# A change to a kernel

A Trainium2 kernel in raw Bass. Each change is traced through the code before it is run; then its result is given, and at the end why.

## The inputs

From the reference program:

~~~python
D_MODEL = 1024
BATCH = 1
SEQ = 256
DEPTH = 2
PLE_DIM = 256
DIFF_HEADS = 8
DIFF_HEAD_DIM = 64
DIFF_V_DIM = 2 * DIFF_HEAD_DIM
MLA_HEADS = 8
MLA_Q_RANK = 384
MLA_KV_RANK = 256
MLA_NOPE_DIM = 64
MLA_ROPE_DIM = 32
MLA_V_DIM = 64
ROPE_THETA = 10000.0
REL_BUCKETS = 32
REL_MAX_DIST = 128
DENSE_FF = 2816
N_EXPERTS = 8
TOP_K = 2
EXPERT_FF = 3584
EXPERT_BLOCK = 128
Q_BLOCK = 128
EPS = 1e-5
DEEPNORM_ALPHA = (2.0 * DEPTH) ** 0.25
DEEPNORM_BETA = (8.0 * DEPTH) ** -0.25
N_DENSE = (DEPTH + 1) // 2
N_MOE = DEPTH // 2
DIFF_Q_COLS = DIFF_HEADS * 2 * DIFF_HEAD_DIM
DIFF_K_COLS = DIFF_HEADS * 2 * DIFF_HEAD_DIM
DIFF_V_COLS = DIFF_HEADS * DIFF_V_DIM
GATE_COLS = 2 * D_MODEL
IN_SIZES = (DIFF_Q_COLS, DIFF_K_COLS, DIFF_V_COLS, MLA_Q_RANK, MLA_KV_RANK, MLA_ROPE_DIM, GATE_COLS)
IN_SPLIT_IDX = [sum(IN_SIZES[:j + 1]) for j in range(len(IN_SIZES) - 1)]
IN_COLS = sum(IN_SIZES)
GRID_W = 64
EPS_2 = 1e-6
A_HEADS = 8
A_KV_HEADS = 2
A_HEAD_DIM = 64
A_BLOCK = 128
def setup_inputs(seed=0):
    out = dict(first_inputs(seed))
    for name, value in second_inputs(seed + 1).items():
        if name != "x":
            out[name + "_2"] = value
    return out
def setup_inputs(seed=0):
    import zlib
    import numpy as np
    out = dict(_drawn_inputs(seed))
    spreads = {}
    factors = {'b_gate': 4.847,
     'diff_subln_g': 3.43,
     'mla_q_norm_g': 4.995,
     'mla_kv_norm_g': 7.088,
     'q_norm_g_2': 8.0,
     'k_norm_g_2': 8.0}
    for name, (base, spread) in spreads.items():
        noise = np.random.default_rng([zlib.crc32(name.encode()), seed]).standard_normal(out[name].shape)
        drawn = base * np.exp(spread * noise) if base else spread * noise
        out[name] = jnp.asarray(drawn.astype(out[name].dtype))
    for name, factor in factors.items():
        out[name] = (out[name] * factor).astype(out[name].dtype)
    return out
~~~

## The kernel

This version passes the check below. Parts that the changes do not touch are left out, as marked.

~~~python
import math
from contextlib import ExitStack
from dataclasses import dataclass
import concourse.bass as bass
from concourse import mybir
from concourse.alu_op_type import AluOpType as ALU
F32 = mybir.dt.float32
F32R = mybir.dt.float32r
I32 = mybir.dt.int32
I16 = mybir.dt.int16
ACT = mybir.ActivationFunctionType
AX = mybir.AxisListType
# ... lines 13 to 18 left out
ALL = slice(None)
# ... lines 20 to 37 left out
    def up(self, name, *keys, by=1):
        if name not in self.sems:
            self.sems[name] = self.new(name)
        self.n[name] = self.n.get(name, 0) + by
        for key in keys:
            self.found[key] = (self.sems[name], self.n[name])
        return self.sems[name], by
    def at(self, *key):
        if self.known is None:
            return None, 0
        return self.known[key]
    def counted(self):
        self.known, self.found, self.n = self.found, {}, {}
class Memory:
# ... lines 52 to 56 left out
        self.ps = [ctx.enter_context(nc.psum_tensor(f"ps{i}", [128, 1024], F32)) for i in range(4)]
# ... lines 58 to 62 left out
        self.ident = t("ident", [128, 128])
# ... lines 64 to 73 left out
    def first(self, t, hl, c):
# ... lines 75 to 77 left out
        with ExitStack() as c0:
            self.oa, self.ob = t("oa", [128, 2, 1024], F32, c0), t("ob", [128, 2, 512], F32, c0)
            of = self.oa[:, :, :].rearrange("p a b -> p (a b)")
# ... lines 81 to 190 left out
        self.S = [t(f"S{k}", [128, 2, 4, 64], F32, c) for k in range(2)]
        self.u, self.dwT, self.qdT = two("u", [128, 512]), two("wT", [128, 4, 128]), two("qdT", [128, 4, 128])
        self.R, self.W, self.Q = two("R", [128, 8, 128]), two("W", [128, 2, 512]), two("Q", [128, 512])
        self.E = [r[:, 0:4, :].rearrange("p a b -> p (a b)") for r in self.R]
        self.A = [[self.gm[:, 1, d, :] for d in range(2)], two("A", [128, 512])]
        self.qkT = [[t(f"qkT{tt}{d}", [128, 512], F32, c) for d in range(2)] for tt in range(2)]
        self.kd = two("kd", [128, 512])
        self.zs = t("zs", [128, 2, 512], F32, c)
class Gemm:
    def __init__(self, stage, x, W, form, kt, n0, w, needs=()):
# ... lines 201 to 206 left out
class Plan:
# ... lines 208 to 217 left out
        for step in self.order:
# ... lines 219 to 228 left out
    def mixer(self, i):
        a, m = self.a, self.m
        W = a["w_in"][i]
        xt = [("xT", "x0", 4)] if i == 0 else [("xT", "f0", 1)]
        job = []
        for nm, n0 in (("q", 0), ("k", 1024)):
# ... lines 235 to 325 left out
    def moe(self):
        a, m, o = self.a, self.m, self.order
        for ex in range(8):
            W1, W3, W2 = a["expert_w1"][0, ex], a["expert_w3"][0, ex], a["expert_w2"][0, ex]
# ... lines 330 to 348 left out
    def mixer2(self, l):
        a, m, o = self.a, self.m, self.order
        W = a["w_in_2"][l]
# ... lines 352 to 357 left out
        bd = self.gemm(("bd2", l), "conv", m.xT, W, "a", 8, 2304, 32, xt)
# ... lines 359 to 366 left out
        gs, gt, gp = ([(nm, l, hp) for hp in range(4)] for nm in ("gs", "gt", "gp"))
# ... lines 368 to 384 left out
    def delta(self, l, fill):
# ... lines 386 to 391 left out
        for step in range(2):
            K = [(l, step, d) for d in range(2)]
            o += [("t0",) + k for k in K]
            for k in range(1, 6):
                scan = step == 1 and k < 3
                o += [("lq", k) + c for c in K]
                if scan:
                    o += [("s1", l, 0, k - 1)]
                if k in (3, 4):
                    o += [("kd",) + K[k - 3]]
                if k == 5:
                    o += [("dr",) + c for c in K]
# ... lines 404 to 410 stand in the diff
        for n in range(2):
            o += [("s1", l, 1, n), ("s2", l, 1, n)]
        o += [("dend", l), fill[2], ("odT", l)] + fill[3:]
# ... lines 414 to 426 left out
class Engine:
    def __init__(self, k, e):
        self.e, self.p, self.m, self.a, self.c = e, k.plan, k.m, k.a, k.counts
        self.at = k.counts.at
        self.prev, self.next_unit, self.tiles = None, 0, 2
    def up(self, name, *keys):
        sem, by = self.c.up(name, *keys)
        self.prev = (sem, self.c.n[name])
        return sem, by
# ... lines 436 to 441 stand in the diff
        order, j = self.p.order, 0
        while j < len(order):
            if order[j][0] == "begin":
# ... lines 445 to 481 left out
class Tensor(Engine):
# ... lines 483 to 490 left out
    def fill(self, key, *free):
        while self.n % 4 in self.open:
            self.n += 1
        s = self.n % 4
        self.n += 1
        for f in self.free[s]:
            self.e.wait_ge(*self.at(*f))
        self.free[s] = free
        self.p.slot[key] = s
        return self.m.ps[s]
    def do(self, step):
        what, a = step[0], step[1:]
# ... lines 503 to 582 left out
        elif what in ("dd", "de", "kq", "gram", "qkT", "t0", "lq", "lu", "du", "s1", "s2"):
            self.delta(what, *a)
        elif what == "odT":
            self.e.wait_ge(*self.at("odn", a[0]))
            ps, src = self.fill(("odT",) + a, ("odT",) + a), self.m.odn[:, :, :, :].rearrange("p y h n -> p y (h n)")
# ... lines 588 to 603 left out
        ps, (xh, xl) = self.psum(*g), G.x
# ... lines 605 to 632 left out
        ps = self.psum(*g)
# ... lines 634 to 665 left out
        ps = self.fill(key, key)
# ... lines 667 to 680 left out
        ps = self.fill(("xT", tag, t), ("xT", tag, t))
# ... lines 682 to 685 left out
        ps = self.fill(key, key)
# ... lines 687 to 692 left out
        e, m, key = self.e, self.m, ("far", i)
        ps = self.fill(key, ("bias", i))
# ... lines 695 to 707 left out
        e, m, ps = self.e, self.m, self.psum("far", i)
# ... lines 709 to 727 left out
        ps = self.fill(("ms", i, hp), ("ms", i, hp))
# ... lines 729 to 737 left out
        ps = self.fill(key, key)
# ... lines 739 to 745 left out
        ps = self.fill(("mp", i, hp), ("ob", i, hp))
# ... lines 747 to 759 left out
        ps = self.fill(("ds", i, h), ("ds", i, h))
# ... lines 761 to 768 left out
        ps = self.fill(("dv", i, h), ("oa", i, h))
# ... lines 770 to 776 left out
        ps = self.psum("dv", i, h)
# ... lines 778 to 783 left out
        ins = e.matmul(ps[:, 512:640], m.wT[:, b, 256:384], v(0), start=True, stop=True)
# ... lines 785 to 788 left out
        ps = self.fill(("pos",), ("cnt",))
# ... lines 790 to 795 left out
        ins = e.matmul(ps[0:1, 16:24], m.tri[:, 1, 0:1], m.mask[:, 1, :], start=False, stop=True)
# ... lines 797 to 802 left out
        for half in range(2):
# ... lines 804 to 814 left out
        ps = self.fill(("turn", ex), ("selgT", ex))
# ... lines 816 to 822 left out
        ps = self.fill(("ac", ex, cb), ("hTe", ex, cb))
# ... lines 824 to 831 left out
        ps = self.fill(("sc", ex, cb), ("y", ex, cb))
# ... lines 833 to 841 left out
        key = ("ctr", l, j)
        ps = self.fill(key, key)
# ... lines 844 to 851 left out
        ps = self.fill(("gTq", l), ("gTq", l))
# ... lines 853 to 858 left out
        ps = self.fill(("gTk", l), ("gTk", l))
# ... lines 860 to 868 left out
        ps = self.fill(("gs", l, hp), ("gs", l, hp))
# ... lines 870 to 875 left out
    def grid_values(self, l, hp):
        e, m, b = self.e, self.m, hp % 2
        ps = self.fill(("gp", l, hp), ("ob2", l, hp))
# ... lines 879 to 886 left out
        ins.then_inc(*self.up("mm_grid", ("full", "gp", l, hp)))
    def delta(self, what, *a):
        if what in ("dd", "de", "kq", "gram", "qkT"):
# ... lines 890 to 894 left out
    def delta_front(self, what, l, t=0, d=0):
        e, m = self.e, self.m
        key = (what, l, t, d) if what in ("de", "qkT") else (what, l, t) if what != "dd" else (what, l)
        if what == "dd":
            e.wait_ge(*self.at("ld", "mk", l))
            e.wait_ge(*self.at("beta", l))
# ... lines 901 to 903 left out
            for c in range(2):
                r = slice(64 * c, 64 * c + 64)
                for d in range(2):
                    e.matmul(v(r, 512 * c)[:, :, 8 * d:8 * d + 8], m.mk[r, 1 - d, :], m.bd[r, :, 16 + 8 * d:24 + 8 * d],
                             start=True, stop=True)
                e.matmul(v(r, 512 * c + 32), m.mk[r, 2, :], g(c), start=True, stop=True)
            for c in range(2):
                ins = e.matmul(v(ALL, 512 * c + 64), m.mk[64 * c:64 * c + 64, 2, 0:1].broadcast_to([64, 128]), g(c),
# ... lines 912 to 923 stand in the diff
            ps = self.fill(key, key)
            for j in range(2):
                for r_ in range(4):
                    ins = e.transpose(ps[:, j * 512 + r_ * 128:j * 512 + r_ * 128 + 128],
                                      m.qkv[:, 1 - j, t, r_ * 128:r_ * 128 + 128], m.ident[:, :])
        elif what == "gram":
# ... lines 930 to 932 left out
            for j in range(2):
                for r_ in range(4):
                    for c in range(2):
                        for a_ in range(2):
                            hp, s = slice(64 * a_, 64 * a_ + 64), slice(64 * c, 64 * c + 64)
                            w = a_ * 512 + j * 256 + r_ * 64
                            ins = e.matmul(ps[s, w:w + 64], kq[hp, j, r_, s], kq[hp, 0, r_, s], start=True, stop=True)
# ... lines 940 to 987 stand in the diff
                    r, o = slice(64 * c, 64 * c + 64), 512 * (c ^ d) + h * 64
                    ins = e.matmul(ps[r, o:o + 64], m.W[d][r, 1, h * 64:h * 64 + 64], m.R[d][r, h, 0:64], start=True, stop=True)
        ins.then_inc(*self.up("mm_delta", ("full", "u", l, step)))
# ... lines 991 to 1008 stand in the diff
        rows = [slice(64 * (n ^ d), 64 * (n ^ d) + 64) for d in range(2)]
        half = lambda h: slice(64 * (h % 2), 64 * (h % 2) + 64)
        w = lambda h: h % 2 * 512 + h // 2 * 64
        if what == "s1":
            if first:
                return
            if n == 0:
                for d in range(2):
                    e.wait_ge(*self.at("qdT", l, step, d))
# ... lines 1018 to 1023 left out
            ins.then_inc(*self.up("mm_delta", ("full", "s1") + N))
# ... lines 1025 to 1030 left out
            ins.then_inc(*self.up("mm_delta", ("full", "sq") + N))
            return
        if n == 0:
            for d in range(2):
                e.wait_ge(*self.at("kd", l, step, d))
# ... lines 1036 to 1040 left out
        ps = self.fill(("s2",) + N, ("S",) + N)
# ... lines 1042 to 1046 left out
        ins.then_inc(*self.up("mm_delta", ("full", "s2") + N))
# ... lines 1048 to 1051 left out
            e.wait_ge(*self.at("full", "sq", *N))
        for h in range(8):
            for d in range(2):
                ins = e.matmul(ps[rows[d], w(h):w(h) + 64], m.qkT[step ^ d][d][rows[d], h * 64:h * 64 + 64],
# ... lines 1056 to 1061 stand in the diff
    return bands(ps)[:, :, 0:256].rearrange("p a (r n) -> p a r n", r=4)
def halves(x_):
    return x_.rearrange("p (r a n) -> p a r n", r=4, a=2)
ROWS = [(slice(0, 64), ALL, ALL), (slice(64, 128), 0, 1), (slice(64, 128), 1, 0)]
MIXED = [(0, ALL, slice(0, 4, 3)), (1, 0, 2), (1, 1, 1)]
# ... lines 1067 to 1070 left out
class Scalar(Engine):
# ... lines 1072 to 1079 left out
    def high(self, stage, key, src, dst):
        self.e.wait_ge(*self.at("full", *key))
        self.e.activation(dst, src, ACT.Copy).then_inc(*self.up("hi_" + stage, ("hiT",) + key))
# ... lines 1083 to 1089 left out
    def do(self, step):
        e, m, what, a = self.e, self.m, step[0], step[1:]
# ... lines 1092 to 1141 left out
        elif what == "gates":
            c = slice(2 * a[1], 2 * a[1] + 2)
            e.wait_ge(*self.at("ev", "g", a[0], 2 * a[1] + 1))
            e.activation(m.g[:, c], m.g[:, c], ACT.Sigmoid).then_inc(*self.up("a_gate", ("gate",) + a))
# ... lines 1146 to 1156 left out
        elif what == "route":
# ... lines 1158 to 1161 left out
            e.activation(m.xs[0][:, :, :], m.x[:, :, :], ACT.Copy).then_inc(*self.up("a_route", ("xsh",)))
# ... lines 1163 to 1180 left out
        elif what == "silu":
            e.wait_ge(*self.at("tap", *a))
            e.activation(m.sgd, m.cv[:, :, :], ACT.Sigmoid).then_inc(*self.up("a_conv", ("tsg",) + a))
        elif what == "ctr":
            e.wait_ge(*self.at("full", "ctr", *a))
            e.activation(m.qkv[:, a[1]], bands(self.psum("ctr", *a)), ACT.Copy).then_inc(*self.up("a_conv", ("ctr",) + a))
# ... lines 1187 to 1195 left out
        elif what == "gt":
            e.wait_ge(*self.at("full", "gt", *a))
            e.activation(m.pT2[:, a[1] % 2, :, :], bands(self.psum("gt", *a)), ACT.Copy) \
                .then_inc(*self.up("a_grid", ("gt",) + a))
        elif what == "obT2":
            self.high("grid", ("obT2",) + a, bands(self.psum("obT2", *a), 4), m.oaT2[0][:, :, :])
        elif what == "qknorm":
            self.root(("qk0", a[0]))
# ... lines 1204 to 1209 stand in the diff
            e.wait_ge(*self.at("full", "odT", *a))
            for y, b, q in MIXED:
                e.activation(blocks_of(m.obT3[0])[:, :, q], mixed(self.psum("odT", *a))[:, :, y, b], ACT.Copy) \
                    .then_inc(*self.up("hi_merge2", ("hiT", "odT", y) + a))
# ... lines 1214 to 1217 left out
    def product(self, g, G):
        e, m, nm = self.e, self.m, g[0]
        if nm in ("bo", "bd", "wo", "w2", "w3", "e3", "oat", "od", "wo2", "dn"):
# ... lines 1221 to 1227 left out
        ps = self.psum(*g)
# ... lines 1229 to 1231 left out
        if nm in ("q", "k"):
            dst = m.qT if nm == "q" else m.kT
            e.activation(dst[:, 4 * g[2]:4 * g[2] + 4, :], bands(ps, 4), ACT.Copy).then_inc(*self.up("a_qkv", ("ev",) + g))
# ... lines 1235 to 1237 left out
        elif nm in ("cq", "ck"):
            dst = m.cq if nm == "cq" else m.ck
            e.activation(dst[:, :, :], bands(ps)[:, :, 0:G.w], ACT.Copy).then_inc(*self.up("a_latent", ("ev",) + g))
# ... lines 1241 to 1250 left out
        elif nm == "w1":
            if g[1]:
                e.wait_ge(*self.at("ev", "w3", g[1] - 1))
            e.activation(m.sgm[:, 0:2 * G.w], ps[:, 0:2 * G.w], ACT.Sigmoid).then_inc(*self.up("a_ffn", ("sgm", g[1])))
        elif nm == "pp":
            gP = m.gP if g[1] == 0 else m.gP1
            e.activation(gP[:, g[2]], bands(ps), ACT.Copy).then_inc(*self.up("a_ple", ("ev",) + g))
        elif nm == "pg":
# ... lines 1259 to 1261 left out
            e.activation(gE[:, :, :], bands(ps), ACT.Sigmoid).then_inc(*self.up("a_ple", ("ev",) + g))
        elif nm == "rt":
            e.activation(m.lgt[:, :, :], bands(ps)[:, :, 0:8], ACT.Copy).then_inc(*self.up("a_route", ("ev",) + g))
        elif nm == "e1":
# ... lines 1266 to 1270 left out
            e.activation(m.hb[:, cb % 2, 0:self.tiles, :], bands(ps)[:, 0:self.tiles, :], ACT.Sigmoid) \
                .then_inc(*self.up("a_moe", ("hbs", ex, cb)))
        elif nm == "e2":
            e.activation(m.hb[:, g[2], 0:self.tiles, :], bands(ps)[:, 0:self.tiles, :], ACT.Copy) \
                .then_inc(*self.up("a_moe", ("ev",) + g))
        elif nm == "dc":
            if g[2] == 2:
# ... lines 1278 to 1286 stand in the diff
            e.activation(m.gm[:, (g[2] + 2) % 4], bands(ps), ACT.Sigmoid).then_inc(*self.up("a_gate2", ("ev",) + g))
        elif nm == "qa":
            e.activation(m.qk[:, :, 0:8, :], ps[:, :].rearrange("p (t h n) -> p t h n", t=2, n=64), ACT.Copy) \
                .then_inc(*self.up("a_grid", ("ev",) + g))
        elif nm == "ka":
            pv = ps[:, :].rearrange("p (t h n) -> p t h n", t=2, n=64)
            e.activation(m.qk[:, :, 8:10, :], pv[:, :, 0:2, :], ACT.Copy)
            e.activation(m.va[:, :, :, :], pv[:, :, 2:4, :], ACT.Copy).then_inc(*self.up("a_grid", ("ev",) + g))
# ... lines 1295 to 1303 left out
    def convolved(self, l, cb, k):
        e, m = self.e, self.m
        n = min(512, 2816 - 512 * cb) // 128
        if k == 0:
            e.wait_ge(*self.at("ftap", l, cb, 0))
            e.activation(m.sgf[:, 0:n, :], m.co[0][:, 0:n, :], ACT.Sigmoid).then_inc(*self.up("a_ffn2", ("fsg", l, cb)))
# ... lines 1310 to 1313 left out
    def beta(self, g, ps):
        e, m, l = self.e, self.m, g[1]
        e.activation(m.bd[:, :, :], bands(ps)[:, :, 0:32], ACT.Copy).then_inc(*self.up("a_beta", ("ev",) + g))
        e.wait_ge(*self.at("ld", "al1", l))
        e.wait_ge(*self.at("ld", "al0", l))
# ... lines 1319 to 1324 left out
        e.activation(m.bd[:, :, 0:16], m.bd[:, :, 0:16], ACT.Sigmoid).then_inc(*self.up("a_beta", ("beta", l)))
    def heads(self, stage, key, dst, h0, hc, dk):
        self.e.wait_ge(*self.at("full", *key))
        self.e.activation(dst[:, h0:h0 + hc, :],
                          self.psum(*key)[0:dk, 0:hc * 256].rearrange("p (h n) -> p h n", h=hc), ACT.Copy) \
            .then_inc(*self.up("a_" + stage, key))
    def soft(self, stage, s, mx, sm, b, parts, ready, key):
# ... lines 1332 to 1337 left out
        ins.then_inc(*self.up("a_" + stage, key))
# ... lines 1339 to 1348 left out
        key = ("xT", tag, t)
# ... lines 1350 to 1375 left out
    def delta(self, what, *a):
        e, m = self.e, self.m
        d = a[-1]
        if what == "dd":
# ... lines 1380 to 1383 left out
            for a_ in range(2):
                hp = slice(64 * a_, 64 * a_ + 64)
                for c in range(2):
                    src = ps[hp, 512 * c + 64:512 * c + 96].rearrange("p (t r a) -> p t r a", t=2, a=2)[:, :, :, a_]
                    ins = e.activation(m.gt[hp, c], src, ACT.Exp)
            ins.then_inc(*self.up("a_delta", ("sme",) + a))
        elif what == "de":
            e.wait_ge(*self.at("e1", *a))
            e.activation(m.E[d], m.E[d], ACT.Exp, scale=-1.0).then_inc(*self.up("a_delta", ("e2",) + a))
        elif what == "kq":
            self.copy(("kq",) + a, ("kq",) + a, m.W[a[1]][:, :, :], 0, 1024, 2)
# ... lines 1395 to 1407 stand in the diff
        else:
            for n in range(2):
                self.copy(("u",) + a, ("u",) + a + (n,), m.u[n][:, :], 512 * n, 512)
# ... lines 1411 to 1420 stand in the diff
        self.e.activation(dst, src.rearrange("p (r n) -> p r n", r=parts) if parts else src, ACT.Copy) \
            .then_inc(*self.up("a_delta", key))
class Vector(Engine):
    def weights(self, u):
# ... lines 1425 to 1434 left out
    def rsqrt(self, key, dst, src, scale, eps, post=1.0):
        e = self.e
        e.wait_ge(*self.prev)
        e.tensor_scalar(dst, src, scale, eps, ALU.mult, ALU.add).then_inc(*self.up("d_root", ("rs",) + key))
# ... lines 1439 to 1444 left out
        e, m, what, a = self.e, self.m, step[0], step[1:]
# ... lines 1446 to 1538 left out
            e.tensor_tensor(m.cv[:, :, :], m.cv[:, :, :], m.sgd, ALU.mult).then_inc(*self.up("d_conv", ("cv",) + a))
# ... lines 1540 to 1562 left out
        elif what in ("dd", "de", "gram", "M0", "lu", "dr", "du"):
            self.delta(what, *a)
        elif what in ("s1", "s2"):
# ... lines 1566 to 1608 left out
        e.tensor_tensor(m.dt[:, :, :], self.psum("step")[:, 0:8].unsqueeze(1).broadcast_to([128, 4, 8]),
                        m.own[:, 0:4].unsqueeze(2).broadcast_to([128, 4, 8]), ALU.mult) \
            .then_inc(*self.up("d_table", ("dt",)))
    def put_bias(self, i):
        e, m, ps = self.e, self.m, self.psum("far", i)
        e.wait_ge(*self.at("full", "bias", i))
        if i < 8:
            k = slice(16 * i, 16 * i + 16)
            dst = m.bias[:, :, :].rearrange("p h (a n) -> p h a n", a=3)[:, :, 0:3:2, k]
            src = bands(ps)[:, :, 0:128].rearrange("p a (n h) -> p h a n", h=8)
            mask = m.cmask[:, :].rearrange("p (a n) -> p a n", a=3)[:, 0:3:2, k].unsqueeze(1).broadcast_to([128, 8, 2, 16])
        else:
            k = slice(128 + 32 * (i - 8), 160 + 32 * (i - 8))
            dst = m.bias[:, :, k]
            src = ps[:, 0:256].rearrange("p (n h) -> p h n", h=8)
            mask = m.cmask[:, k].unsqueeze(1).broadcast_to([128, 8, 32])
        e.tensor_tensor(dst, src, mask, ALU.add).then_inc(*self.up("d_bias", ("bias", i)))
    def angles(self):
# ... lines 1627 to 1641 left out
        src = m.ang
        for c in (c1, c2, c3):
# ... lines 1644 to 1646 left out
            src = m.r1
# ... lines 1648 to 1659 left out
    def latent_norm(self, i):
        e, m = self.e, self.m
        e.wait_ge(*self.at("ev", "ck", i))
        for nm, dst, n, g, gn, o in (("cq", m.cq, 384, m.gq, "gq", 0), ("ck", m.ck, 256, m.gk, "gk", 2)):
            sq, x_ = m.qr[:, :, 0:n], dst[:, :, 0:n]
# ... lines 1665 to 1713 left out
        key = ("obT", i)
# ... lines 1715 to 1804 left out
        xx, ps = (m.y0 if g[0] == "w2" else m.x)[:, t, 512:1024], bands(self.psum(*g))[:, t, :]
# ... lines 1806 to 1812 left out
        key = ("xT", tag, t)
        self.low("ln", key, bands(self.psum(*key), 8), self.m.xT, (ALL, ALL, slice(t * 128, t * 128 + 128)))
    def product(self, g, G):
        e, m, nm = self.e, self.m, g[0]
        if g in JOINT:
            return
        if nm in ("q", "k", "v", "cq", "ck", "uq", "ukv", "pp", "rt", "e2", "dc", "gm", "qa", "ka"):
            return
        ps = self.psum(*g)
# ... lines 1822 to 1830 left out
        if nm == "g":
            for t in range(2):
                e.wait_ge(*self.at("ld", "g", *g[1:], t))
# ... lines 1834 to 1840 left out
        elif nm in ("bd", "od"):
# ... lines 1842 to 1847 left out
            e.tensor_tensor(dst[:, :, cols], dst[:, :, cols], gate[:, 2 + g[2]], ALU.add) \
                .then_inc(*self.up("d_merge", ("m" if nm == "bd" else "md",) + g[1:]))
# ... lines 1850 to 1856 left out
        elif nm in ("wo2", "dn"):
# ... lines 1858 to 1883 left out
            e.tensor_tensor(hh, bands(ps)[:, 0:self.tiles, :], hh, ALU.mult).then_inc(*self.up("d_moe", ("ev",) + g))
        elif nm == "e3":
            hh = m.hb[:, g[2] % 2, 0:self.tiles, :]
            e.wait_ge(*self.at("ev", "e1", *g[1:]))
# ... lines 1888 to 1897 stand in the diff
            e.tensor_tensor(m.gm[:, 2 + g[2]], bands(ps), m.gm[:, 2 + g[2]], ALU.mult) \
                .then_inc(*self.up("d_gate", ("ev",) + g))
    def rank(self):
        e, m = self.e, self.m
        e.wait_ge(*self.at("ev", "rt"))
        e.wait_ge(*self.at("ld", "rv"))
# ... lines 1904 to 1940 left out
        ps = self.psum("pos")
# ... lines 1942 to 1949 left out
    def select(self, ex):
        e, m = self.e, self.m
        if ex == 0:
            e.wait_ge(*self.prev)
            e.wait_ge(*self.at("ld", "iota"))
# ... lines 1955 to 1986 left out
    def head_norm(self, sem, key, x3, n, g, sq, o, scale, post, done, first=()):
# ... lines 1988 to 2046 left out
    def beta(self, g):
# ... lines 2048 to 2052 left out
        e.wait_ge(*self.at("ld", "al1", l))
# ... lines 2054 to 2064 left out
    def delta(self, what, *a):
        e, m, K = self.e, self.m, a[-3:]
# ... lines 2067 to 2071 left out
        if what == "dd":
# ... lines 2073 to 2078 left out
            ins.then_inc(*self.up("d_delta"))
# ... lines 2080 to 2082 left out
            ins.then_inc(*self.up("d_delta", ("sm0", l)))
            e.wait_ge(*self.at("sme", l))
            e.tensor_tensor(m.dsm[:, 3], m.dsm[:, 1], m.bd[:, :, 0:16], ALU.mult).then_inc(*self.up("d_delta", ("sm3", l)))
        elif what == "de":
# ... lines 2087 to 2090 left out
            e.tensor_tensor(heads(m.E[d]), heads(self.psum("de", *a)[:, 0:512]), wide(sm(0, t, d)), ALU.subtract) \
                .then_inc(*self.up("d_delta", ("e0",) + a))
            e.wait_ge(*self.prev)
            e.tensor_tensor(heads(m.E[d]), heads(m.E[d]), mask(16 + d), ALU.max).then_inc(*self.up("d_delta", ("e1",) + a))
        elif what == "gram":
# ... lines 2096 to 2098 left out
            for d in range(2):
                e.wait_ge(*self.at("e2", *a, d))
                e.tensor_tensor(halves(m.A[t][d]), product(0), halves(m.E[d]), ALU.mult).then_inc(*self.up("d_delta", ("A0",) + a + (d,)))
                if t == 1:
                    e.wait_ge(*self.at("full", "qkT", l, 0, d))
                e.tensor_tensor(halves(m.Q[d][:, :]), product(1), halves(m.E[d]), ALU.mult) \
                    .then_inc(*self.up("d_delta", ("Q0",) + a + (d,)))
        elif what == "M0":
            U = heads(self.first_inverse(K))
            e.wait_ge(*self.at("M0", *K))
            e.scalar_tensor_tensor(U, U, -1.0, mask(3), ALU.mult, ALU.add).then_inc(*self.up("d_delta", ("T0",) + K))
# ... lines 2110 to 2118 stand in the diff
            e.wait_ge(*self.at("full", "lq", 5, *K))
            e.tensor_tensor(m.R[d][:, :, 0:64], vh, wide(m.bd[:, t, 8 * d:8 * d + 8]), ALU.mult)
            e.tensor_tensor(m.R[d][:, :, 64:128], kh, wide(sm(3, t, d)), ALU.mult).then_inc(*self.up("d_delta", ("R",) + K))
        else:
            for d in range(2):
                t, K = a[1] ^ d, a + (d,)
                e.wait_ge(*self.at("full", "lu", 5, *K))
                e.tensor_tensor(heads(m.Q[d][:, :]), heads(m.qkv[:, 0, t, :]), wide(sm(1, t, d)), ALU.mult) \
                    .then_inc(*self.up("d_delta", ("qf",) + K))
    def delta_scan(self, what, l, step, n):
# ... lines 2129 to 2131 left out
        before = (l, step, 0) if n else (l, 0, 1)
        if what == "s1":
# ... lines 2134 to 2141 left out
            e.tensor_tensor(halves(m.u[n][:, :]), halves(m.u[n][:, :]), part, ALU.subtract) \
                .then_inc(*self.up("d_delta", ("vn",) + N))
# ... lines 2144 to 2147 left out
            ins.then_inc(*self.up("d_delta", ("sg",) + N))
            return
        ps = self.psum("s2", *N)
# ... lines 2151 to 2159 left out
        ins.then_inc(*self.up("d_delta", ("S",) + N))
        if step:
# ... lines 2162 to 2164 left out
            e.tensor_tensor(oo, oo, result(self.psum("o", *N)), ALU.add).then_inc(*self.up("d_delta", ("od",) + N))
    def delta_end(self, l):
# ... lines 2167 to 2171 left out
        of = m.odn[:, :, :, :].rearrange("p t h n -> p t (h n)")
        e.wait_ge(*self.prev)
        e.wait_ge(*self.at("zn", l))
        e.tensor_tensor(of, of, m.zs[:, :, :], ALU.mult).then_inc(*self.up("d_delta", ("odn", l)))
    def convolve(self, l, cb, k):
# ... lines 2177 to 2179 left out
        if (cb, k) == (0, 0):
            e.wait_ge(*self.at("ld", "cwf", l))
# ... lines 2182 to 2201 left out
class Pool(Engine):
# ... lines 2203 to 2225 left out
        for step in self.p.order:
            self.do(step)
    def do(self, step):
        e, m, w, what, a = self.e, self.m, self.a, step[0], step[1:]
# ... lines 2230 to 2261 left out
        elif what == "gains":
            for half in range(2):
                e.wait_ge(*self.at("xg", 7, half, 4))
# ... lines 2265 to 2276 left out
        elif what == "cstart":
# ... lines 2278 to 2282 left out
            self.rows(("gg", l, 1), m.gg[:, 1, :], w["k_norm_g_2"][l:l + 1, :], 64)
            self.rows(("al0", l), m.al[:, 0, :], w["dn_a_log_2"][l].rearrange("(x d) h -> x (d h)", x=1), 16)
            self.rows(("al1", l), m.al[:, 1, :], w["dn_dt_bias_2"][l].rearrange("(x d) h -> x (d h)", x=1), 16)
            self.load(("mk", l), m.mk[:, :, :], w["c_dn"])
# ... lines 2287 to 2294 stand in the diff
        elif what == "gram":
            for d in range(2):
                self.delta_decayed(*a, d)
        elif what == "M0":
            self.delta_mask(0, *a)
        elif what == "lq":
            self.delta_mask(*a)
        elif what == "kd":
# ... lines 2303 to 2305 left out
            e.wait_ge(*(self.at("full", "o", l, 0, 1) if step else self.at("full", "t0", l, 0, d)))
            e.tensor_tensor(heads(m.kd[d][:, :]), heads(m.qkv[:, 1, t, :]),
                            m.dsm[:, 2, t, 8 * d:8 * d + 8].unsqueeze(2).broadcast_to([128, 8, 64]), ALU.mult) \
                .then_inc(*self.up("p_delta", ("kd",) + a))
# ... lines 2310 to 2317 left out
    def delta_decayed(self, l, t, d):
# ... lines 2319 to 2321 left out
        e.tensor_tensor(heads(m.A[t][d][:, :]), heads(m.A[t][d][:, :]),
                        m.bd[:, t, 8 * d:8 * d + 8].unsqueeze(2).broadcast_to([128, 8, 64]), ALU.mult) \
            .then_inc(*self.up("p_delta", ("Ab", l, t, d)))
    def delta_mask(self, k, l, step, d):
        e, m, K = self.e, self.m, (l, step, d)
        t = step ^ d
        heads = lambda x_: x_.rearrange("p (h n) -> p h n", h=8)
        if k > 1:
            e.wait_ge(*self.at("full", "lq", k - 1, *K))
        elif k == 0:
            e.wait_ge(*(self.at("E", 5, l, 0, d) if step else self.at("Ab", l, t, d)))
        elif step:
            e.wait_ge(*self.at("full", "dT", l, 0, d))
# ... lines 2335 to 2337 left out
        e.tensor_tensor(heads(m.E[d] if k else self.first_inverse(K)), heads(m.A[t][d][:, :]),
                        m.mk[:, 4 + 6 * d + k, :].unsqueeze(1).broadcast_to([128, 8, 64]), ALU.mult) \
            .then_inc(*self.up("p_delta", (("E", k) if k else ("M0",)) + K))
class Sync(Engine):
# ... lines 2342 to 2344 left out
    def run(self):
        e, m, p = self.e, self.m, self.p
        e.wait_ge(*self.at("ld", "x"))
        for u, (W, k0, kc, n0, w) in enumerate(p.units):
            if u >= NRAW:
                e.wait_ge(*self.at("lo", u - NRAW))
            src = W[k0 * 128:(k0 + kc) * 128, n0:n0 + w].rearrange("(c p) n -> p c n", p=128)
            dst = m.raw[u % NRAW][:, 0:kc * w].rearrange("p (c n) -> p c n", c=kc)
            e.dma_start(dst, src).then_inc(*self.c.up(f"raw{u % NRAW}", ("raw", u), by=16))
        e.wait_ge(*self.at("ev", "dn", 1, 0))
        for t in range(2):
            e.wait_ge(*self.at("ev", "dn", 1, 1, t))
            e.dma_start(self.out[0, t * 128:t * 128 + 128, :], m.x[:, t, :]).then_inc(*self.c.up("result", ("result",), by=16))
        e.wait_ge(*self.at("result"))
# ... lines 2359 to 2369 left out
        for engine in (Tensor, Scalar, Vector, Pool, Sync):
# ... lines 2371 to 2419 left out
    step = np.tile(np.eye(32) - np.eye(32, k=1), (1, 4)).astype(f)
# ... lines 2421 to 2448 left out
~~~

## The check

Each version is built for the chip and then run in the instruction-level simulator with its race detector on. The run must end, and the outputs must be finite and agree with the reference within bounds. A version can fail by a data race, a semaphore race, a deadlock, NaN or inf, wrong values, a read of memory that it has not written, or a refusal by the build. The simulator fills memory that was never written with NaN and refuses most reads of bytes that still belong to an earlier tile.

## Change 1, to the kernel above

~~~diff
--- before.py
+++ after.py
@@ -404,7 +404,9 @@
                 o += [("lu", k) + c for c in K]
                 if scan:
                     o += [("s2", l, 0, k - 1)]
-            o += fill[1:2] if step == 0 else []
+                if step == 1 and k == 3:
+                    o += [("zn", l)]
+            o += fill[1:2] + [("zsig", l)] if step == 0 else []
             o += [("du", l, step)]
             if step == 0:
                 o += [("M0", l, 1, d) for d in range(2)]
@@ -436,6 +438,8 @@
     def first_inverse(self, K):
         _, step, d = K
         return self.m.A[d][d] if step else self.m.kd[d]
+    def spread(self, t, d):
+        return self.m.R[d][:, 4:8, :].rearrange("p a b -> p (a b)") if t else self.m.kd[d]
     def psum(self, *key):
         return self.m.ps[self.p.slot[key]]
     def run(self):
@@ -912,12 +916,10 @@
                                start=True, stop=True)
         elif what == "de":
             ps = self.fill(key, ("e0", l, t, d))
-            for h in range(8):
-                for c in range(2):
-                    r = slice(64 * c, 64 * c + 64)
-                    ins = e.matmul(ps[r, h * 64:h * 64 + 64],
-                                   m.bd[r, t, 16 + 8 * d + h:17 + 8 * d + h].broadcast_to([64, 64]), m.mk[r, 1 - d, :],
-                                   start=True, stop=True)
+            e.wait_ge(*self.at("spread", l, t, d))
+            for c in range(2):
+                r = slice(64 * c, 64 * c + 64)
+                ins = e.matmul(ps[r, 0:512], m.mk[r, 2, :], self.spread(t, d)[r, :], start=True, stop=True)
         elif what == "kq":
             if t == 0:
                 e.wait_ge(*self.at("qkn", l))
@@ -940,48 +942,55 @@
         else:
             e.wait_ge(*self.at("Q0", l, t, d))
             ps = self.fill(key, key)
-            ins = self.blocks(ps, (0, lambda r, h: m.Q[d][r, h * 64:h * 64 + 64], lambda r, h: m.mk[r, 3, :], 0, 0))
+            ins = self.blocks_turned(ps, m.Q[d])
         ins.then_inc(*self.up("mm_delta", ("full",) + key))
-    def blocks(self, ps, *products):
+    def blocks_turned(self, ps, src):
         for h in range(8):
             for c in range(2):
-                for o, left, right, i, j in products:
-                    ri, rj = slice(64 * (c ^ i), 64 * (c ^ i) + 64), slice(64 * (c ^ j), 64 * (c ^ j) + 64)
-                    ins = self.e.matmul(ps[rj, o + h * 64:o + h * 64 + 64], left(ri, h), right(ri, h), start=True, stop=True)
+                r, s = slice(64 * c, 64 * c + 64), slice(h * 64, h * 64 + 64)
+                ins = self.e.matmul(ps[r, s], src[r, s], self.m.mk[r, 3, :], start=True, stop=True)
+        return ins
+    def turn_pairs(self, out, src):
+        for r_ in range(4):
+            ins = self.e.transpose(out(r_), src[:, 128 * r_:128 * r_ + 128], self.m.ident[:, :])
         return ins
     def delta_inverse(self, what, *a):
         e, m = self.e, self.m
-        of = lambda x_: lambda r, h: x_[r, h * 64:h * 64 + 64]
-        eye = lambda r, h: m.mk[r, 3, :]
         key = (what,) + a
         if what == "du":
             self.delta_used(*a)
             return
         K, k, d = a[-3:], a[0], a[-1]
-        T, TT, Q, U = of(m.W[d][:, 0, :]), of(m.W[d][:, 1, :]), of(m.Q[d]), of(self.first_inverse(K))
+        T, TT, Q = m.W[d][:, 0, :], m.W[d][:, 1, :], m.Q[d]
         if what == "t0":
             e.wait_ge(*self.at("T0", *K))
-            ps = self.fill(key, ("T",) + K)
-            ins = self.blocks(ps, (512, U, eye, 0, 0), (0, eye, U, 0, 1))
+            ps = self.fill(key, ("TT",) + K)
+            ins = self.blocks_turned(ps, self.first_inverse(K))
         elif what == "lq":
-            e.wait_ge(*(self.at("TT", *K) if k == 1 else self.at("W1", k - 1, *K)))
+            e.wait_ge(*(self.at("TT", *K) if k == 1 else self.at("W", k - 1, *K)))
             e.wait_ge(*self.at("E", k, *K))
             ps = self.fill(key, ("q", k) + K)
-            ins = self.blocks(ps, (0, of(m.E[d]), TT, 0, 1))
+            for r_, c, a_ in QUARTERS:
+                r, s = half(c), span(128 * r_ + 64 * a_)
+                ins = e.matmul(ps[half(a_), span(512 * c + 64 * r_)], m.E[d][r, s], TT[r, s], start=True, stop=True)
+            ins.then_inc(*self.up("mm_delta", ("full",) + key))
+            key = ("tr",) + a
+            ps = self.fill(key, ("T", k) + K)
+            ins = self.turn_pairs(lambda r_: ps[:, span(128 * r_, 128)], TT)
         else:
-            e.wait_ge(*(self.at("T", *K) if k == 1 else self.at("W0", k - 1, *K)))
             e.wait_ge(*self.at("q", k, *K))
-            ps = self.fill(key, ("W0" if k < 5 else "W1", k) + K)
-            if k < 5:
-                ins = self.blocks(ps, (512, T, Q, 1, 0), (0, Q, T, 1, 1))
-            else:
-                ins = self.blocks(ps, (512, T, Q, 1, 0))
+            e.wait_ge(*self.at("T", k, *K))
+            ps = self.fill(key, ("W", k) + K)
+            for r_, c, a_ in QUARTERS:
+                r = half(a_)
+                ins = e.matmul(ps[half(c), span(512 * a_ + 64 * r_)], T[r, span(128 * r_ + 64 * c)], Q[r, span(256 * c + 64 * r_)],
+                               start=True, stop=True)
         ins.then_inc(*self.up("mm_delta", ("full",) + key))
     def delta_used(self, l, step):
         e, m = self.e, self.m
         ps = self.fill(("u", l, step), ("u", l, step, 1))
         for d in range(2):
-            e.wait_ge(*self.at("W1", 5, l, step, d))
+            e.wait_ge(*self.at("W", 5, l, step, d))
             e.wait_ge(*self.at("R", l, step, d))
             for h in range(8):
                 for c in range(2):
@@ -991,18 +1000,12 @@
         for d in range(2):
             K = (l, step, d)
             ps = self.fill(("dT",) + K, ("qdT",) + K)
-            self.across_chunks(ps, 0, lambda r, h: m.R[d][r, h, 64:128], lambda r, h: m.W[d][r, 1, h * 64:h * 64 + 64])
+            for r_, c, a_ in QUARTERS:
+                r, h = half(c), 2 * r_ + a_
+                e.matmul(ps[half(a_), span(512 * c + 64 * r_)], m.R[d][r, h, 64:128], m.W[d][r, 1, span(64 * h)], start=True, stop=True)
             e.wait_ge(*self.at("qf", *K))
-            ins = self.across_chunks(ps, 256, lambda r, h: m.Q[d][r, h * 64:h * 64 + 64], lambda r, h: m.mk[r, 3, :])
+            ins = self.turn_pairs(lambda r_: ps[:, span(512 * (r_ // 2) + 256 + 128 * (r_ % 2), 128)], m.Q[d])
             ins.then_inc(*self.up("mm_delta", ("full", "dT") + K))
-    def across_chunks(self, ps, o, left, right):
-        for r_ in range(4):
-            for c in range(2):
-                for a_ in range(2):
-                    h, w = 2 * r_ + a_, 512 * c + o + r_ * 64
-                    r = slice(64 * c, 64 * c + 64)
-                    ins = self.e.matmul(ps[64 * a_:64 * a_ + 64, w:w + 64], left(r, h), right(r, h), start=True, stop=True)
-        return ins
     def delta_scan(self, what, l, step, n):
         e, m, N = self.e, self.m, (l, step, n)
         first, S = step == 0 and n == 0, m.S[n % 2]
@@ -1056,6 +1059,11 @@
                                m.u[n][rows[d], h * 64:h * 64 + 64], start=first, stop=first or h > 5)
         ins.then_inc(*self.up("mm_delta", ("full", "o") + N))
         self.open.discard(self.p.slot[("o",) + N])
+QUARTERS = [(r_, c, a_) for r_ in range(4) for c in range(2) for a_ in range(2)]
+def half(k):
+    return slice(64 * k, 64 * k + 64)
+def span(o, n=64):
+    return slice(o, o + n)
 def bands(ps, n=2):
     return ps[:, :].rearrange("p (t n) -> p t n", t=n)
 def result(ps):
@@ -1204,6 +1212,10 @@
             self.root(("qk1", a[0]))
         elif what in ("dd", "de", "kq", "qkT", "t0", "lq", "du", "s2"):
             self.delta(what, *a)
+        elif what == "zsig":
+            e.wait_ge(*self.at("ev", "z", *a))
+            e.activation(m.zs[:, :, :], m.odn[:, :, :, :].rearrange("p t h n -> p t (h n)"), ACT.Sigmoid) \
+                .then_inc(*self.up("a_delta", ("zsg",) + a))
         elif what == "dend":
             self.root(("out", a[0]))
         elif what == "odT":
@@ -1278,9 +1290,10 @@
                 e.wait_ge(*self.at("tap", g[1], 0))
             e.activation(m.cin[g[2] % 2][:, :, 2:258], bands(ps, 4), ACT.Copy).then_inc(*self.up("a_conv", ("ev",) + g))
         elif nm == "z":
+            zr = m.odn[:, :, :, :].rearrange("p t h n -> p t (h n)")
             for r, t, y in ROWS:
-                ins = e.activation(m.zs[r, y, :], bands(ps)[r, t, :], ACT.Sigmoid)
-            ins.then_inc(*self.up("a_conv", ("zsg", g[1])))
+                ins = e.activation(zr[r, y, :], bands(ps)[r, t, :], ACT.Copy)
+            ins.then_inc(*self.up("a_conv", ("ev",) + g))
         elif nm == "bd2":
             self.beta(g, ps)
         elif nm == "gm":
@@ -1395,13 +1408,15 @@
         elif what == "qkT":
             self.copy(("qkT",) + a, ("qkT",) + a, m.qkT[a[1]][d][:, :], 0, 512)
         elif what == "t0":
-            self.copy(("t0",) + a, ("TT",) + a, m.W[d][:, 1, :], 512, 512)
-            self.copy(("t0",) + a, ("T",) + a, m.W[d][:, 0, :], 0, 512)
+            self.copy(("t0",) + a, ("TT",) + a, m.W[d][:, 1, :], 0, 512)
         elif what == "lq":
-            self.copy(("lq",) + a, ("q",) + a, m.Q[d][:, :], 0, 512)
+            e.wait_ge(*self.at("full", "lq", *a))
+            e.activation(bands(m.Q[d][:, :]), bands(self.psum("lq", *a))[:, :, 0:256], ACT.Copy).then_inc(*self.up("a_delta", ("q",) + a))
+            self.copy(("tr",) + a, ("T",) + a, m.W[d][:, 0, :], 0, 512)
         elif what == "s2":
             l, step, n = a
             if step == 0:
+                e.wait_ge(*self.at("zr", l))
                 e.wait_ge(*self.at("full", "o", *a))
                 e.activation(halves(m.odn[:, n, :, :].rearrange("p h n -> p (h n)")), result(self.psum("o", *a)), ACT.Copy) \
                     .then_inc(*self.up("a_delta", ("od",) + a))
@@ -1411,10 +1426,11 @@
             for d in range(2):
                 K = a + (d,)
                 e.wait_ge(*self.at("full", "dT", *K))
-                for nm, dst, o in (("wT", m.dwT[d], 0), ("qdT", m.qdT[d], 256)):
-                    src = bands(self.psum("dT", *K))[:, :, o:o + 256].rearrange("p c (r n) -> p c r n", r=4)
-                    e.activation(dst[:, :, :].rearrange("p r (c n) -> p c r n", c=2), src, ACT.Copy) \
-                        .then_inc(*self.up("a_delta", (nm,) + K))
+                ps = bands(self.psum("dT", *K))
+                e.activation(m.dwT[d][:, :, :].rearrange("p r (c n) -> p c r n", c=2),
+                             ps[:, :, 0:256].rearrange("p c (r n) -> p c r n", r=4), ACT.Copy).then_inc(*self.up("a_delta", ("wT",) + K))
+                e.activation(bands(m.qdT[d].rearrange("p r n -> p (r n)")), ps[:, :, 256:512], ACT.Copy) \
+                    .then_inc(*self.up("a_delta", ("qdT",) + K))
     def copy(self, full, key, dst, o, n, parts=0):
         src = self.psum(*full)[:, o:o + n]
         self.e.wait_ge(*self.at("full", *full))
@@ -1888,10 +1904,7 @@
             e.wait_ge(*self.at("full", *g))
             e.tensor_tensor(hh, bands(ps)[:, 0:self.tiles, :], hh, ALU.mult).then_inc(*self.up("d_moe", ("ev",) + g))
         elif nm == "z":
-            e.wait_ge(*self.at("zsg", g[1]))
-            for r, t, y in ROWS:
-                ins = e.tensor_tensor(m.zs[r, y, :], bands(ps)[r, t, :], m.zs[r, y, :], ALU.mult)
-            ins.then_inc(*self.up("d_conv", ("ev",) + g))
+            return
         elif nm == "oat":
             e.wait_ge(*self.at("ev", "gm", g[1], g[2]))
             e.wait_ge(*self.at("full", *g))
@@ -2110,9 +2123,8 @@
         elif what == "lu":
             k, ps = a[0], self.psum("lu", *a)
             e.wait_ge(*self.at("full", "lu", *a))
-            for j in (1, 0) if k < 5 else (1,):
-                w = m.W[d][:, j, :]
-                e.tensor_tensor(w, w, ps[:, 512 * j:512 * j + 512], ALU.subtract).then_inc(*self.up("d_delta", (f"W{j}",) + a))
+            TT = halves(m.W[d][:, 1, :])
+            e.tensor_tensor(TT, TT, result(ps), ALU.subtract).then_inc(*self.up("d_delta", ("W",) + a))
         elif what == "dr":
             t = K[1] ^ d
             kh, vh = (heads(m.qkv[:, j, t, :]) for j in (1, 2))
@@ -2287,8 +2299,24 @@
             self.rows(("ng", l), m.ng[:, :], w["dn_out_norm_g_2"][l:l + 1, :], 64)
         elif what == "dd":
             l = a[0]
+            e.wait_ge(*self.at("beta", l))
+            e.wait_ge(*self.at("ld", "mk", l))
+            e.wait_ge(*self.at("full", "gp", l, 3))
+            e.wait_ge(*self.at("full", "ctr", l, 2))
+            for t in range(2):
+                for d in range(2):
+                    e.tensor_tensor(self.spread(t, d).rearrange("p (h n) -> p h n", h=8),
+                                    m.bd[:, t, 16 + 8 * d:24 + 8 * d].unsqueeze(2).broadcast_to([128, 8, 64]),
+                                    m.mk[:, 1 - d, :].unsqueeze(1).broadcast_to([128, 8, 64]), ALU.mult) \
+                        .then_inc(*self.up("p_delta", ("spread", l, t, d)))
+        elif what == "zsig":
+            zs, zr = m.zs[:, :, :], m.odn[:, :, :, :].rearrange("p t h n -> p t (h n)")
+            e.wait_ge(*self.at("zsg", *a))
+            e.tensor_tensor(zs, zs, zr, ALU.mult).then_inc(*self.up("p_delta", ("zr",) + a))
+        elif what == "zn":
+            l = a[0]
             zs = m.zs[:, :, :].rearrange("p t (h n) -> p (t h) n", n=64)
-            e.wait_ge(*self.at("ev", "z", l))
+            e.wait_ge(*self.at("zr", l))
             e.wait_ge(*self.at("ld", "ng", l))
             e.tensor_tensor(zs, zs, m.ng[:, :].unsqueeze(1).broadcast_to([128, 16, 64]), ALU.mult) \
                 .then_inc(*self.up("p_delta", ("zn", l)))
~~~

### Trace

1. Hunks in order.
 - Plan: `zn` is added at step 1, k=3; `zsig` is added after `fill[1:2]` at step 0.
 - `spread(t, d)`: `kd[d]` for t=0, `R[d][:, 4:8]` for t=1.
 - `de`: 16 small matmuls become 2 of N=512.
 - `blocks` becomes `blocks_turned` and `turn_pairs`; `t0`, `lq`, `lu` get new layouts, with an extra PSUM slot `tr`.
 - `dT`: the q half is made by whole transposes.
 - `QUARTERS`, `half`, `span` are added.
 - Scalar: `zsig`; `z` now evacuates raw into `odn`; `t0`, `lq`, `s2`, `du` copies are changed.
 - Vector: `z` returns at once; `lu` makes one subtraction.
 - Pool: `dd` builds the spreads; `zsig` and `zn` are separate steps.

2. `de` values. The old result is sum over k of bd[k,h]·mk[k,1-d,j], the same for every output row. The new one takes `m.mk[r, 2, :]` as lhsT over spread = bd·mk. It is equal if plane 2 is all ones. In `dd`, both `m.mk[r, 2, :]` and `mk[..., 2, 0:1].broadcast_to` serve as summing operands, which fits a plane of ones; the table itself is left out. N=512 fp32 is one bank, 2048 bytes, and the two c tiles write partitions 0-63 and 64-127.

3. Do spread bytes survive until `de` reads them? `E[d]` is `R[d][:, 0:4]`, so t=1 is disjoint from E. `dr` overwrites R only after `full lq 5`, later on PE. For t=0, `kd[d]` next takes M0 at step 0, where Pool waits `Ab(l, d, d)`. For d=0 that follows `de(0,0)` through e2 and A0. For d=1 it follows `de(1,1)`, while kd[1] was read by `de(0,1)`. The Trainium skill's TensorE page says MATMULs start and complete in program order; with t=0 traced before t=1 this holds. The loop over `de` is left out, but it serves t=0's gram before t=1's.

4. Are old readers of kd and R finished when layer 1's spread is written? Pool waits `full ctr l 2`, a PE increment of the new layer. Layer 0's s2, du and dT reads are earlier PE work, so they are complete. The writes of R by Vector's `dr` precede `du` through `at("R", ...)`. The waits on `beta` and `ld mk` cover the sources.

5. Could `full gp l 3` or `full ctr l 2` close a cycle with `spread`? That requires gp or ctr after `de` on PE. The deciding plan lines, 368-391, are left out; nothing printed places either there.

6. `t0`. TT at offset 0 is U^T per chunk, through `src[r, s]` and eye. The old code put the same product at 512 and copied from 512; now both sides use 0. The free key `("TT",)+K` is what Scalar raises.

7. `lq`, by hand for r_=1, c=1, a_=0 (head 2). lhsT is E[64:128, 128:192], rhs is TT in the same place, out is ps[0:64, 576:640]. Scalar copies bands 0:256, so it lands at Q[0:64, 320:384]. `lu` reads `span(256*1 + 64)` = 320:384: agrees. Transposed pair r_=1 puts TT^T for a_=0, c=1 at T[0:64, 192:256]; `lu` reads `span(128 + 64)` = 192:256. Its lhsT^T is TT, giving TT·E^T·TT. The old left operand was U = TT^T, so the same product.

8. `lu` output for that trip: ps[64:128, 64:128]. Vector takes `result(ps)`, band a_=0, r=1, against `halves(TT)`, column 128·1+64·0. Head 2 of chunk 1 is updated. For the last trip, r_=3, c=1, a_=1: out ps[64:128, 704:768], matching head 7. All columns 0:256 of both bands are written, so nothing unwritten is read.

9. Row tiles in one bank? The page on PSUM warns of different row tiles into one bank. In `lq` row tile c writes bank c; in `lu` row tile a_ writes bank a_; in `dT` row tile c writes bank c. `dT`'s transposes span all rows and follow in order on the same array rows. No product accumulates, so a cleared written-bit loses nothing.

10. Hazards between trips. `lq` k+1 waits `("W", k)`, which follows `lu` k; so Q and T are overwritten only after `lu` k has read them. Pool writes E after `full lq k-1`. `lu` waits both q and T. `du` waits `("W", 5, ...)`, raised as `("W",)+a` with a=(5,l,step,d). Every renamed wait has its producer.

11. Slots. Two `lq` steps now take four fills. If one slot were held open there would be three: the fourth fill would return to the first and wait `("q", k)` of d=0. Scalar raises that from a matmul already issued, so it cannot stall for ever. The 128-column transposes read `tr` columns 0:512.

12. `dT` q half: pair r_=2 goes to 512+256+0 = 768. `bands(ps)[:, :, 256:512]` band 1, offset 0, goes to flat qdT column 256 = r_ 2. Inside, columns run (c, k), the old `p r (c n)` layout. `dwT` is unchanged in layout. Handle `.rearrange` is already applied to `kd[d]` through `heads(self.first_inverse(K))`.

13. z path. Scalar writes `odn` raw with three activations, the last raising `("ev","z",l)`; the page on PSUM gives ScalarE's queue as strict FIFO. `zsig` waits it, writes zs; Pool waits `zsg`, multiplies, raises `zr`. Scalar's `s2` waits `zr` before writing odn over it. `zn` waits `zr`; `dend` waits `zn`. No gap in the chain.

14. Is the z product before `zsig` in Scalar's order? The old Pool `dd` waited `("ev","z",l)` before any `gram` work, and PE's `t0` needs Pool's M0. So z had to come before `t0` on PE, or the passing version would have stopped. That puts it ahead of `zsig`.

15. Does `odn` hold other live data when z lands? Its previous reader, layer 0's `odT`, precedes layer 1 by dependency. Whether `odn` shares bytes with convolution or grid scratch is decided in left-out lines of `Memory`.

16. Forecast: layouts, names and waits agree on every printed line. The riskiest new access is the early use of `odn` as staging, closed on the late side by `e.wait_ge(*self.at("zr", l))`; its early side rests on unseen allocation. A pass is expected; if not, a data race on that alias is the likeliest fault.

Verdict before the run: it passes the check (chance of passing: 80 in 100).

### Result

The version passed the check.

## Why change 1 passed

A near version failed with a data race:

~~~text
PsumBankConflict: PSUM bank conflict (core 0): Activation READ(ps1) and the earlier PE WRITE(ps1) both use PSUM bank 2, partitions 0-31, and nothing orders them: the earlier instruction is PE instruction #10008 and engine Activation is only synchronized with PE instructions through #10006.
Prior Instruction I-33565 :  PE Matmult out=[dt.float32@ps1_set+384:[[1024, 128], [1, 128]]] in=[dt.float32@ident_15_set:[[128, 128], [1, 128]], dt.float32@W0_165_set+640:[[1024, 128], [1, 128]]] start_tensor_calc=True stop_tensor_calc=True is_transpose=True tile_size=(128, 128) tile_position=(0, 0) 
[cut]
~~~

From that version to this one (the hunks that bear on the fault; one other is left out):

~~~diff
--- before.py
+++ after.py
@@ -951,8 +951,7 @@
                 ins = self.e.matmul(ps[r, s], src[r, s], self.m.mk[r, 3, :], start=True, stop=True)
         return ins
-    def turn_pairs(self, ps, src):
+    def turn_pairs(self, out, src):
         for r_ in range(4):
-            o = r_ // 2 * 512 + 256 + r_ % 2 * 128
-            ins = self.e.transpose(ps[:, o:o + 128], src[:, 128 * r_:128 * r_ + 128], self.m.ident[:, :])
+            ins = self.e.transpose(out(r_), src[:, 128 * r_:128 * r_ + 128], self.m.ident[:, :])
         return ins
     def delta_inverse(self, what, *a):
@@ -971,5 +970,5 @@
             e.wait_ge(*(self.at("TT", *K) if k == 1 else self.at("W", k - 1, *K)))
             e.wait_ge(*self.at("E", k, *K))
-            ps = self.fill(key, ("T", k) + K)
+            ps = self.fill(key, ("q", k) + K)
             for r_, c, a_ in QUARTERS:
                 r, s = half(c), span(128 * r_ + 64 * a_)
@@ -977,5 +976,6 @@
             ins.then_inc(*self.up("mm_delta", ("full",) + key))
             key = ("tr",) + a
-            ins = self.turn_pairs(ps, TT)
+            ps = self.fill(key, ("T", k) + K)
+            ins = self.turn_pairs(lambda r_: ps[:, span(128 * r_, 128)], TT)
         else:
             e.wait_ge(*self.at("q", k, *K))
@@ -1411,8 +1411,7 @@
             self.copy(("t0",) + a, ("TT",) + a, m.W[d][:, 1, :], 0, 512)
         elif what == "lq":
-            ps = bands(self.psum("lq", *a))
-            for full, key, dst, o in (("lq", "q", m.Q[d][:, :], 0), ("tr", "T", m.W[d][:, 0, :], 256)):
-                e.wait_ge(*self.at("full", full, *a))
-                e.activation(bands(dst), ps[:, :, o:o + 256], ACT.Copy).then_inc(*self.up("a_delta", (key,) + a))
+            e.wait_ge(*self.at("full", "lq", *a))
+            e.activation(bands(m.Q[d][:, :]), bands(self.psum("lq", *a))[:, :, 0:256], ACT.Copy).then_inc(*self.up("a_delta", ("q",) + a))
+            self.copy(("tr",) + a, ("T",) + a, m.W[d][:, 0, :], 0, 512)
         elif what == "s2":
             l, step, n = a
~~~

The riskiest place is `lq`, where PE issues two groups in a row and Scalar starts copying after the first. In the near version both groups shared one slot. The products filled columns 0:256 of each 512-column bank, and `turn_pairs` wrote the transposes at 256:512 of the same two banks. Scalar waited only for `full lq` before reading the products, so nothing held it back from the transposes still being written.

The message shows this. PE #10008 writes `ps1_set+384` from `W0_165_set+640`; 384 is the near code's offset for `r_` = 1, and 640 is 512 + 128, the second pair of TT. Activation is synchronized only through #10006, likely the last `lq` product. The columns are disjoint, but the bank is the same.

The line that keeps this version right is `ps = self.fill(key, ("T", k) + K)`, which gives the transposes their own slot. Scalar then reads the `lq` slot while PE writes another one, and reads the `tr` slot only after `full tr`.

`dT` still mixes both groups in one slot safely, because its single increment follows the transposes.

The deciding rule comes from the message, and the Trainium skill's PSUM page agrees: two engines on one bank and quadrant need ordering even when their columns are disjoint.

On a chip. No chip run of this version is shown, and a pass in the simulator leaves that open.

The trace in hindsight. Steps 7 and 11 come nearest: they follow the `lq` and `tr` outputs and count four fills for two `lq` steps, each freed by its own key. Neither asks whether Scalar's read of the products can meet PE's transposes in one bank. Step 9 treats only TensorE's own writes, and step 16 names `odn` as the riskiest access, so the real risk was closed only by implication.

No step's conclusion proved to be false. One sentence of step 11 is wrong as written: the transposes write `tr` columns 0:512, and Scalar's `copy` reads them.

Steps 2, 5 and 15 rested on left-out lines: the plane of ones, the places of `gp` and `ctr`, and the bytes behind `odn`. The pass settles these for the simulator.

To carry over. When a second group of PE writes is added beside one that another engine already evacuates, check whether both lie in the same PSUM bank and quadrants, and whether the reader's wait covers the later group, even if the columns are disjoint.
